# Re-spacing of the early expert-row dot products among the vector engine's projection, attention and output steps

A Trainium2 kernel in raw Bass, reviewed for correctness before it was run.

## The reference

~~~python
import math
import jax, jax.numpy as jnp
from jax import lax
import numpy as np
D_MODEL = 1024
BATCH = 1
SEQ = 512
DEPTH = 1
DEC_BATCH = 1
DEC_SEQ = 512
PAST_LEN = 128
GRID_W = 64
POOL_WINDOWS = (2, 4, 8, 16)
POOL_GROUP = 128
POOL_WIDTH = POOL_GROUP * len(POOL_WINDOWS)
N_HEADS = 8
N_KV_HEADS = 2
HEAD_DIM = 64
Q_WIDTH = N_HEADS * HEAD_DIM
KV_WIDTH = N_KV_HEADS * HEAD_DIM
ROPE_THETA = 10000.0
Q_BLOCK = 128
IN_WIDTH = POOL_WIDTH + Q_WIDTH + 2 * KV_WIDTH + 2 * D_MODEL
N_KEYS = 128
N_EXPERTS = N_KEYS * N_KEYS
PEER_HEADS = 8
PEER_QDIM = 256
PEER_HALF = PEER_QDIM // 2
PEER_TOPK = 16
TOKEN_CHUNK = 128
EPS = 1e-6
kernel_name = "hybrid_pool_gqa_peer_encoder"
def rmsnorm(x, g):
    xf = x.astype(jnp.float32)
    r = lax.rsqrt(jnp.mean(xf * xf, axis=-1, keepdims=True) + EPS)
    return (xf * r).astype(x.dtype) * g
def pool_mixer(p, pool_w, pool_scale):
    B, T, _ = p.shape
    t = jnp.arange(T)
    outs = []
    for gi, w in enumerate(POOL_WINDOWS):
        xg = p[..., gi * POOL_GROUP:(gi + 1) * POOL_GROUP].astype(jnp.float32)
        cs = jnp.concatenate([jnp.zeros((B, 1, POOL_GROUP), jnp.float32), jnp.cumsum(xg, axis=1)], axis=1)
        lo = jnp.clip(t - w // 2, 0, T)
        hi = jnp.clip(t + w - w // 2, 0, T)
        cnt = (hi - lo).astype(jnp.float32)[None, :, None]
        mean = (jnp.take(cs, hi, axis=1) - jnp.take(cs, lo, axis=1)) / cnt
        outs.append(mean - xg)
    pooled = jnp.stack(outs, axis=2).astype(p.dtype)
    mixed = jnp.einsum('btgc,gcd->btgd', pooled, pool_w).reshape(B, T, POOL_WIDTH)
    return mixed * pool_scale
def axial_rope(x, rows, cols):
    half = HEAD_DIM // 2
    quarter = half // 2
    inv_freq = ROPE_THETA ** (-jnp.arange(quarter, dtype=jnp.float32) / quarter)
    def rot(xs, pos):
        ang = pos.astype(jnp.float32)[:, None] * inv_freq
        cos = jnp.cos(ang)[:, None, :]
        sin = jnp.sin(ang)[:, None, :]
        a = xs[..., :quarter].astype(jnp.float32)
        b = xs[..., quarter:].astype(jnp.float32)
        return jnp.concatenate([a * cos - b * sin, b * cos + a * sin], axis=-1)
    out = jnp.concatenate([rot(x[..., :half], rows), rot(x[..., half:], cols)], axis=-1)
    return out.astype(x.dtype)
def gqa_attention(q, k, v):
    B, T = q.shape[0], q.shape[1]
    nb = T // Q_BLOCK
    grp = N_HEADS // N_KV_HEADS
    qb = q.reshape(B, nb, Q_BLOCK, N_KV_HEADS, grp, HEAD_DIM).transpose(1, 0, 2, 3, 4, 5)
    scale = HEAD_DIM ** -0.5
    def block(qblk):
        s = jnp.einsum('bqkgd,bskd->bkgqs', qblk, k).astype(jnp.float32) * scale
        pr = jax.nn.softmax(s, axis=-1).astype(v.dtype)
        return jnp.einsum('bkgqs,bskd->bqkgd', pr, v)
    o = lax.map(block, qb)
    return o.transpose(1, 0, 2, 3, 4, 5).reshape(B, T, Q_WIDTH)
def peer(h, w_query, sub_keys, expert_u, expert_v):
    B, T, D = h.shape
    n = B * T
    hc = h.reshape(n // TOKEN_CHUNK, TOKEN_CHUNK, D)
    def chunk(xc):
        C = xc.shape[0]
        q = (xc @ w_query).reshape(C, PEER_HEADS, 2, PEER_HALF)
        s = jnp.einsum('chpd,hpkd->chpk', q, sub_keys).astype(jnp.float32)
        sv, si = lax.top_k(s, PEER_TOPK)
        cand = (sv[:, :, 0, :, None] + sv[:, :, 1, None, :]).reshape(C, PEER_HEADS, PEER_TOPK * PEER_TOPK)
        cidx = (si[:, :, 0, :, None] * N_KEYS + si[:, :, 1, None, :]).reshape(C, PEER_HEADS, PEER_TOPK * PEER_TOPK)
        top_s, pos = lax.top_k(cand, PEER_TOPK)
        idx = jnp.take_along_axis(cidx, pos, axis=-1)
        gate = jax.nn.softmax(top_s, axis=-1).astype(xc.dtype)
        u = expert_u[idx]
        a = jnp.einsum('cd,chkd->chk', xc, u)
        hid = jax.nn.gelu(a, approximate=False) * gate
        return jnp.einsum('chk,chkd->cd', hid, expert_v[idx])
    return lax.map(chunk, hc).reshape(B, T, D)
def encoder_layer(x, g_mix, w_in, pool_w, pool_scale, q_norm, k_norm, w_pool_out, w_attn_out, w_out,
                  g_ffn, w_query, sub_keys, expert_u, expert_v):
    B, T, _ = x.shape
    ROWS = T // GRID_W
    rows = jnp.repeat(jnp.arange(ROWS), GRID_W)
    cols = jnp.tile(jnp.arange(GRID_W), ROWS)
    h = rmsnorm(x, g_mix)
    z = h @ w_in
    o1 = POOL_WIDTH
    o2 = o1 + Q_WIDTH
    o3 = o2 + KV_WIDTH
    o4 = o3 + KV_WIDTH
    o5 = o4 + D_MODEL
    p = z[..., :o1]
    q = z[..., o1:o2].reshape(B, T, N_HEADS, HEAD_DIM)
    k = z[..., o2:o3].reshape(B, T, N_KV_HEADS, HEAD_DIM)
    v = z[..., o3:o4].reshape(B, T, N_KV_HEADS, HEAD_DIM)
    gate_pool = jax.nn.sigmoid(z[..., o4:o5])
    gate_attn = jax.nn.sigmoid(z[..., o5:])
    pool_branch = pool_mixer(p, pool_w, pool_scale) @ w_pool_out
    q = axial_rope(rmsnorm(q, q_norm), rows, cols)
    k = axial_rope(rmsnorm(k, k_norm), rows, cols)
    attn_branch = gqa_attention(q, k, v) @ w_attn_out
    merged = gate_pool * pool_branch + gate_attn * attn_branch
    x = x + merged @ w_out
    x = x + peer(rmsnorm(x, g_ffn), w_query, sub_keys, expert_u, expert_v)
    return x
def trunk(x, g_mix, w_in, pool_w, pool_scale, q_norm, k_norm, w_pool_out, w_attn_out, w_out,
          g_ffn, w_query, sub_keys, expert_u, expert_v, g_final):
    for l in range(DEPTH):
        x = encoder_layer(x, g_mix[l], w_in[l], pool_w[l], pool_scale[l], q_norm[l], k_norm[l],
                          w_pool_out[l], w_attn_out[l], w_out[l], g_ffn[l], w_query[l], sub_keys[l],
                          expert_u[l], expert_v[l])
    return rmsnorm(x, g_final)
def setup_inputs(seed: int = 0) -> dict:
    key = jax.random.key(seed)
    ks = jax.random.split(key, 17)
    f32 = jnp.float32
    nrm = lambda k, shape: jax.random.normal(k, shape, f32)
    return {
        "x_prompt": nrm(ks[0], (BATCH, SEQ, D_MODEL)),
        "x_sample": nrm(ks[1], (DEC_BATCH, DEC_SEQ, D_MODEL)),
        "g_mix": 1.0 + 0.05 * nrm(ks[2], (DEPTH, D_MODEL)),
        "w_in": nrm(ks[3], (DEPTH, D_MODEL, IN_WIDTH)) * D_MODEL ** -0.5,
        "pool_w": nrm(ks[4], (DEPTH, len(POOL_WINDOWS), POOL_GROUP, POOL_GROUP)) * POOL_GROUP ** -0.5,
        "pool_scale": 1.0 + 0.1 * nrm(ks[5], (DEPTH, POOL_WIDTH)),
        "q_norm": 1.0 + 0.05 * nrm(ks[6], (DEPTH, HEAD_DIM)),
        "k_norm": 1.0 + 0.05 * nrm(ks[7], (DEPTH, HEAD_DIM)),
        "w_pool_out": nrm(ks[8], (DEPTH, POOL_WIDTH, D_MODEL)) * POOL_WIDTH ** -0.5,
        "w_attn_out": nrm(ks[9], (DEPTH, Q_WIDTH, D_MODEL)) * Q_WIDTH ** -0.5,
        "w_out": nrm(ks[10], (DEPTH, D_MODEL, D_MODEL)) * D_MODEL ** -0.5,
        "g_ffn": 1.0 + 0.05 * nrm(ks[11], (DEPTH, D_MODEL)),
        "w_query": nrm(ks[12], (DEPTH, D_MODEL, PEER_HEADS * PEER_QDIM)) * D_MODEL ** -0.5,
        "sub_keys": nrm(ks[13], (DEPTH, PEER_HEADS, 2, N_KEYS, PEER_HALF)) * PEER_HALF ** -0.5,
        "expert_u": nrm(ks[14], (DEPTH, N_EXPERTS, D_MODEL)) * D_MODEL ** -0.5,
        "expert_v": nrm(ks[15], (DEPTH, N_EXPERTS, D_MODEL)) * 0.25,
        "g_final": 1.0 + 0.05 * nrm(ks[16], (D_MODEL,)),
    }
def reference(x_prompt, x_sample, g_mix, w_in, pool_w, pool_scale, q_norm, k_norm, w_pool_out, w_attn_out,
              w_out, g_ffn, w_query, sub_keys, expert_u, expert_v, g_final):
    y_prompt = trunk(x_prompt, g_mix, w_in, pool_w, pool_scale, q_norm, k_norm, w_pool_out, w_attn_out,
                     w_out, g_ffn, w_query, sub_keys, expert_u, expert_v, g_final)
    y_sample = trunk(x_sample, g_mix, w_in, pool_w, pool_scale, q_norm, k_norm, w_pool_out, w_attn_out,
                     w_out, g_ffn, w_query, sub_keys, expert_u, expert_v, g_final)
    return (y_prompt, y_sample)
_drawn_inputs = setup_inputs
def setup_inputs(seed=0):
    import zlib
    import numpy as np
    out = dict(_drawn_inputs(seed))
    spreads = {}
    factors = {'q_norm': 8.0, 'k_norm': 8.0}
    for name, (base, spread) in spreads.items():
        noise = np.random.default_rng([zlib.crc32(name.encode()), seed]).standard_normal(out[name].shape)
        drawn = base * np.exp(spread * noise) if base else spread * noise
        out[name] = __import__('jax').numpy.asarray(drawn.astype(out[name].dtype))
    for name, factor in factors.items():
        out[name] = (out[name] * factor).astype(out[name].dtype)
    return out
~~~

## The kernel before

This version passed the check below.

Parts that the change does not touch are left out, as marked.

~~~python
from contextlib import ExitStack
import concourse.bass as bass
from concourse import mybir
ALU = mybir.AluOpType
ACT = mybir.ActivationFunctionType
AX = mybir.AxisListType
F32 = mybir.dt.float32
U32 = mybir.dt.uint32
P = 128
BATCHES = 2
T = 512
D = 1024
TT = T // P
KD = D // P
WINDOWS = (2, 4, 8, 16)
GROUPS = len(WINDOWS)
HEADS, KV_HEADS, HD = 8, 2, 64
PAIRS = HEADS // KV_HEADS
POOL_W, Q_W, KV_W = GROUPS * P, HEADS * HD, KV_HEADS * HD
QKV_W = Q_W + 2 * KV_W
QK_HEADS = HEADS + KV_HEADS
GRID_W = 64
ROPE_THETA = 10000.0
PEER_HEADS, N_KEYS, TOPK = 8, 128, 16
HALVES = 2 * PEER_HEADS
EPS = 1e-6
CHUNK = 256
LOWEST = -3.0e38
CAND_RUNS = []
CAND = 0
# ... lines 31 to 37 left out
EDGE = 8
BAND_W = 3 * P + 2 * EDGE
BANKS = 6
WSLOTS = 4
RING = 12
FIRST_RING = 8
SLOTS = PEER_HEADS * TOPK
GROUP_OF = ((0, (0, 1)), (0, (2, 3)), (1, (0, 1, 2, 3)))
FIRST_GROUP, LAST_GROUP = (0, 2), (1, 2)
TILES_BEFORE = [sum(len(tiles) for _, tiles in GROUP_OF[:g]) for g in range(len(GROUP_OF) + 1)]
GATHERED = ((0, 0), (0, 1), (1, 0), (1, 1), (1, 2))
DENSE = ((0, 2), (0, 3), (1, 3))
DENSE_T = len(DENSE) * P
EARLY = 2
MERGED = ((0, 0), (0, 1), (0, 2), (0, 3), (1, 3), (1, 0), (1, 1), (1, 2))
FINISHED = ((0, 0), (0, 1), (1, 0), (1, 1), (1, 2), (0, 2), (0, 3), (1, 3))
ORDER = [(what, k, s) for what, k in (("u", 0), ("v", 0), ("u", 1), ("v", 1)) for s in range(SLOTS)]
ORDER += [(what, k, s) for what in "uv" for k in range(EARLY, len(GATHERED)) for s in range(SLOTS)]
ROW = {key: n for n, key in enumerate(ORDER)}
LATER_SLOTS = (8, 9, 10, 11, 0, 1, 2, 3, 4, 5, 6, 7)
SLOT_OF = [n % FIRST_RING if n < SLOTS else LATER_SLOTS[(n - SLOTS) % RING] for n in range(len(ORDER))]
TURN_OF = [SLOT_OF[:n].count(SLOT_OF[n]) for n in range(len(ORDER))]
DOTS_AT = (0, SLOTS, 2 * SLOTS, 3 * SLOTS, 0)
AGAIN = (3, 4)
TOKENS_EACH = 4
W_JOBS = DENSE_T // TOKENS_EACH
JOBS_PER_TILE = P // TOKENS_EACH
BLOCK = 16
BLOCKS = DENSE_T // BLOCK
JOBS_PER_BLOCK = BLOCK // TOKENS_EACH
UNIT_COLS = 8
UNITS = N_KEYS // UNIT_COLS
PLACES = 2
COL_SLOTS = 4
QUARTERS = 4
QUAD_ROWS = P // QUARTERS
QUADS = SLOTS // QUARTERS
SUM_BUFS = 4
SUM_W = 2 * QUAD_ROWS - 1
SEGMENTS = (
    (0, {**{("p", c, tp): 1 for c in range(2) for tp in range(2)}, ("pooled",): 2, ("mixed",): 2,
         **{("gate_pool", d): 2 for d in range(KD)}, **{("pool_out", d): 1 for d in range(KD)}}),
    (1, {**{("query", c, step): 1 for c in range(1, KD) for step in range(4) if step != 2 or c in (2, 3, 4, 5, 6)},
         **{("w", n): 1 for n in range(65, 83, 3)}}))
SUMS_OF, SUM_FIRST, SUM_LAST, SUM_BASE = {}, [], [], []
_done, _all = [0] * EARLY, 0
for _n, (_k, _table) in enumerate(SEGMENTS):
    SUM_FIRST.append(_done[_k])
# ... lines 86 to 90 left out
    SUM_LAST.append(_done[_k] - 1)
assert _done == [QUADS] * EARLY
ROWS_FIRST = 10
LATE_ROWS = (len(GATHERED) - EARLY) * 2 * SLOTS
ROWS_BY = [min(LATE_ROWS, ROWS_FIRST + (j + 1) * (LATE_ROWS - ROWS_FIRST) // (N_KEYS - 3)) for j in range(N_KEYS)]
PIECE = 2
PIECES = {2: (3, 0), 3: (0, 0), 4: (3, 2), 5: (0, 2), 6: (3, 4)}
PARTS_AT = {2: 1, 3: 2, 0: 4, 1: 9}
PARTS_SENT = {0: PEER_HEADS // PIECE - 1, EARLY: 2}
MERGE_AT = {1: (2, PARTS_SENT[EARLY] * PIECE), 9: (3, 0), 26: (4, 0)}
AGAIN_AT = {3: 3, 5: 4}
GATE_EXP_AT = {10: 2, 20: 3, 37: 4}
SOFTMAX_AT = {20: 2, 40: 3, 60: 4}
GELU_AT = {24: 2, 46: 3, 67: 4}
WEIGH_AT = {28: 2, 50: 3, 72: 4}
FINISH_AT = {32: 0, 36: 1, 90: 2, 111: 3}
STORE_LATER = 3
# ... lines 108 to 110 left out
STEPS_BEFORE = [HEADS * n for n in TILES_BEFORE]
# ... lines 112 to 114 left out
BOTH = [(2 * tp, 2 * tp + 1) for tp in range(TT // 2)]
def jobs_of(g):
# ... lines 117 to 133 left out
    for d in range(KD):
        yield (g, "pool_out", d), (g, "pool_out", d // 4)
    if g == FIRST_GROUP[b]:
        for gg in range(g, LAST_GROUP[b] + 1):
# ... lines 138 to 152 left out
    for c in range(KD // 2):
        for d in (2 * c, 2 * c + 1):
            yield (g, "gate_attn", d), (g, "gate_attn", c)
        for d in (2 * c, 2 * c + 1):
            yield (g, "attn_out", d), (g, "attn_out", d // 4)
    if g == LAST_GROUP[1]:
        yield (g, "ids", 1), None
# ... lines 160 to 179 left out
CHOSEN_AFTER = 2
# ... lines 181 to 184 left out
JOB, CHUNKS, LAST_JOB = {}, [], {}
# ... lines 186 to 197 left out
def encoder_kernel(nc, x_prompt, x_sample, w_in, pool_w, w_pool_out, w_attn_out, w_out, w_query,
# ... lines 199 to 202 left out
    with ctx:
        def sb(name, shape, dt=F32):
            return ctx.enter_context(nc.sbuf_tensor(name, shape, dt))
        def sem(name):
            return ctx.enter_context(nc.semaphore(name))
        def sems(name, n):
            return [sem(f"{name}{i}") for i in range(n)]
        banks = [ctx.enter_context(nc.psum_tensor(f"bank{i}", [P, 512], F32)) for i in range(BANKS)]
        o_banks = [ctx.enter_context(nc.psum_tensor(f"o_bank{i}", [P, PAIRS, P], F32)) for i in range(2)]
# ... lines 212 to 216 left out
        h2 = sb("h2", [P, TT, D])
        ring = sb("ring", [P, FIRST_RING, D])
        region_p = sb("region_p", [P, TT * POOL_W + GROUPS * T])
        region_q = sb("region_q", [P, TT * QKV_W + 2 * QK_HEADS * HD])
# ... lines 221 to 300 left out
        def ring_row(n):
            slot = SLOT_OF[n]
            return ring[:, slot, :] if slot < FIRST_RING else spare[slot - FIRST_RING]
        h2_late = (h2[:, 0, :], h2[:, 1, :], h2[:, 0, :], h2[:, 1, :], consts[:, 0:D])
        def x1_last(b, t):
            return h2[:, t - EARLY, :] if b == 0 and t >= EARLY else x1s[b][:, t, :]
        x1_dram = nc.dram_tensor("x1_late", (P, EARLY * D), F32, kind="Internal").ap()
        h2t_dram = nc.dram_tensor("h2_late", (P, KD, EARLY * P), F32, kind="Internal").ap()
# ... lines 309 to 311 left out
        def chosen(d):
            b, t = DENSE[d]
            return idx_f[:, b, t, :], chosen_j[:, d, :], gate[:, b, t, :]
        ids_f = idx_f[:, 1, EARLY, :]
        def turned_ids(k):
            return idx[:, 1, k * SLOTS:(k + 1) * SLOTS]
# ... lines 318 to 322 left out
        weight_dram = nc.dram_tensor("expert_weights", (P, UNITS, BLOCKS, UNIT_COLS * BLOCK), F32, kind="Internal").ap()
# ... lines 324 to 326 left out
        UNIT = UNIT_COLS * DENSE_T
# ... lines 328 to 388 left out
        def _(sp):
# ... lines 390 to 406 left out
            for g in range(len(GROUP_OF)):
                for n, chunk in enumerate(chunk_order(g)):
# ... lines 409 to 413 left out
                    if name in w_in_cols:
                        at0 = w_in_cols[name] + c * CHUNK
                        src = w_in[:, at0:at0 + CHUNK].rearrange("(k p) n -> p k n", p=P)
                        dst = dst.rearrange("p (k n) -> p k n", k=KD)
                    elif name == "pool_out":
                        src = w_pool_out[:, c * 512:(c + 1) * 512].rearrange("(g p) n -> p g n", p=P)
                        dst = dst.rearrange("p (g n) -> p g n", g=GROUPS)
                    elif name == "attn_out":
                        dst = dst.rearrange("p (j n) -> p j n", j=PAIRS)
                        for half in range(KV_HEADS):
# ... lines 424 to 478 left out
            for j in range(COL_SLOTS, N_KEYS):
# ... lines 480 to 484 left out
                if j == X1_BACK_AT:
                    sp.wait_ge(x1_spilled, 16)
                    all_used(sp, ("u", len(GATHERED) - 1))
                    sp.dma_start(h2[:, 0:EARLY, :].rearrange("p a d -> p (a d)"), x1_dram).then_inc(x1_back, 16)
                load_column(j)
        FIRST_ALL, CONSTS_ALL = 2 * 16, 7 * 16
        def chunk_landed(eng, chunk):
            m = CHUNKS.index(chunk)
            count = 0
            for n in range(m % WSLOTS, m + 1, WSLOTS):
                count += 2 if CHUNKS[n][1] == "attn_out" else 1
            eng.wait_ge(w_loaded[m % WSLOTS], 16 * count)
            return m % WSLOTS
        @block.tensor
        def _(pe):
# ... lines 500 to 530 left out
            def sum_rows(*key):
# ... lines 532 to 537 left out
                for r in quads:
                    rows = [ROW["v", k, QUARTERS * r + q] for q in range(QUARTERS)]
                    for n in rows:
                        landed(pe, n)
                    pe.wait_ge(sum_w_ready, SUM_BASE[part] + r - SUM_FIRST[part] + 1)
                    for half in range(2):
                        for q, n in enumerate(rows):
                            ins = nc.tensor.matmul(sums[half][q * QUAD_ROWS:(q + 1) * QUAD_ROWS, :],
                                                   sum_ws[part][:, r % SUM_BUFS, q,
# ... lines 547 to 632 left out
            def attention(g):
# ... lines 634 to 636 left out
                def scores(m):
# ... lines 638 to 643 left out
                    for half in range(KV_HEADS):
                        rows = slice(half * HD, (half + 1) * HD)
                        ins = nc.tensor.matmul(pair[half][:], qTs[g][rows, j, (t - t0) * P:(t - t0 + 1) * P],
                                               kTs[b][rows, :], start=True, stop=True)
                        done(ins, g, "s", 2 * m + half)
                def values(m):
# ... lines 650 to 672 left out
            for g, (b, tiles) in enumerate(GROUP_OF):
# ... lines 674 to 685 left out
                for d in range(KD):
                    feature_major((g, "pool_out", d), (g, "pool_out", d // 4), mixedTs[b], d % 4 * P, GROUPS)
                    if g == FIRST_GROUP[1]:
                        sum_rows("pool_out", d)
                if g == FIRST_GROUP[b]:
                    pe.wait_ge(roped, TT * (b + 1))
# ... lines 692 to 700 left out
                for c in range(KD // 2):
# ... lines 702 to 706 left out
                    for d in (2 * c, 2 * c + 1):
                        feature_major((g, "attn_out", d), (g, "attn_out", d // 4), attnT, d % 4 * P, PAIRS)
                if g == LAST_GROUP[1]:
                    turn_ids(g, 1)
# ... lines 711 to 791 left out
        def _(act):
# ... lines 793 to 822 left out
            def weigh_until(part, last):
                k = SEGMENTS[part][0]
                last = min(last, SUM_LAST[part] + 1)
                for r in range(prepared[part], last):
                    if r == SUM_FIRST[part]:
# ... lines 828 to 881 left out
            def pool_gates(g):
# ... lines 883 to 886 left out
                if g == FIRST_GROUP[1]:
                    for d in range(KD):
                        filled(act, g, "pool_out", d)
                        weigh_sums("pool_out", d)
            def attention(g):
                b = GROUP_OF[g][0]
# ... lines 893 to 1035 left out
            def finish(n):
# ... lines 1037 to 1039 left out
                else:
                    k = GATHERED.index((b, t))
                    if k < EARLY:
                        act.wait_ge(sums_added, max(part for part in range(len(SEGMENTS)) if SEGMENTS[part][0] == k) + 1)
                    else:
# ... lines 1045 to 1101 left out
        def _(pool):
            for n, (what, k, s) in enumerate(ORDER):
                b, t = GATHERED[k]
                turned = what == "v" and k < EARLY
                if turned and s == 0:
                    pool.wait_ge(ids_turned, k + 1)
# ... lines 1108 to 1125 left out
        def _(dve):
# ... lines 1127 to 1135 left out
            def link(ins):
                step(ins)
                sync()
            dotted = [0]
            def dot(count):
                for d in range(dotted[0], dotted[0] + count):
                    k, s = divmod(d, SLOTS)
                    n = ROW["u", k, s]
                    landed(dve, n)
                    row = ring_row(n)
                    nc.vector.tensor_tensor_reduce(row, row, h2_late[k], 1.0, 0.0, ALU.mult, ALU.add,
                                                   dots[:, DOTS_AT[k] + s:DOTS_AT[k] + s + 1]).then_inc(
                                                       slot_used[SLOT_OF[n]], 1)
                dotted[0] += count
            added = [EARLY * SLOTS]
            def add(count):
                for d in range(added[0], added[0] + count):
# ... lines 1153 to 1162 left out
                added[0] += count
            def rows(count):
                dots_left = min(count, len(GATHERED) * SLOTS - dotted[0])
                dot(dots_left)
                add(count - dots_left)
            def norm1(b):
                dve.wait_ge(std_ready, b + 1)
                link(nc.vector.reciprocal(stat[:, 0, :], stat[:, 0, :]))
                for t in range(TT):
                    nc.vector.tensor_scalar(xas[b][:, t, :], xas[b][:, t, :], stat[:, 0, t:t + 1], None,
                                            ALU.mult).then_inc(xr_ready, 1)
            def square_heads(b, rows=0):
                if b == 0:
                    dve.wait_ge(consts_loaded, CONSTS_ALL)
                for t in range(TT):
                    if t % 2 == 0:
                        for c in range(2):
                            moved(dve, FIRST_GROUP[b], "q", c, t // 2)
                        moved(dve, FIRST_GROUP[b], "kv", t // 2)
                    dot(rows)
                    qk = qkv[b][:, t, 0:Q_W + KV_W]
                    link(nc.vector.tensor_tensor(rope1, qk, qk, ALU.mult))
                    link(nc.vector.tensor_reduce(head_stat[:, t, :], rope1.rearrange("p (h d) -> p h d", d=HD),
                                                 AX.X, ALU.add))
                dve.sem_inc(head_sq_ready, 1)
            def rotate(b, rows=0):
                dve.wait_ge(head_std_ready, b + 1)
                link(nc.vector.reciprocal(head_stat[:], head_stat[:]))
                for t in range(TT):
                    dot(rows)
                    heads = qkv[b][:, t, 0:Q_W + KV_W].rearrange("p (h d) -> p h d", d=HD)
                    r1, r2 = (r.rearrange("p (h d) -> p h d", d=HD) for r in (rope1, rope2))
                    link(nc.vector.tensor_tensor(r1, heads, head_stat[:, t, :].unsqueeze(2).to_broadcast(
                        [P, QK_HEADS, HD]), ALU.mult))
                    step(nc.vector.tensor_tensor(heads[:, 0:HEADS, :], r1[:, 0:HEADS, :],
                                                 qk_norm_sb[:, 0:1, :].to_broadcast([P, HEADS, HD]), ALU.mult))
                    link(nc.vector.tensor_tensor(heads[:, HEADS:, :], r1[:, HEADS:, :],
                                                 qk_norm_sb[:, 1:2, :].to_broadcast([P, KV_HEADS, HD]), ALU.mult))
                    step(nc.vector.tensor_tensor(r1, heads, rope[:, t, 0:1, :].to_broadcast([P, QK_HEADS, HD]),
                                                 ALU.mult))
                    for q in range(2):
                        src = heads.rearrange("p h (a q d) -> p h a q d", a=2, q=2)[:, :, :, 1 - q, :]
                        dst = r2.rearrange("p h (a q d) -> p h a q d", a=2, q=2)[:, :, :, q, :]
                        sin = rope[:, t, 1:2, :].rearrange("p o (a q d) -> p o a q d", a=2, q=2)[:, :, :, q, :]
                        step(nc.vector.tensor_tensor(dst, src, sin.to_broadcast([P, QK_HEADS, 2, HD // 4]), ALU.mult))
                    sync()
                    pairs = qkv[b][:, t, 0:Q_W].rearrange("p (j a d) -> p a j d", j=PAIRS, d=HD)
                    for half in range(KV_HEADS):
                        hs = slice(half * PAIRS, (half + 1) * PAIRS)
                        step(nc.vector.tensor_tensor(pairs[:, half], r1[:, hs, :], r2[:, hs, :], ALU.add))
                    link(nc.vector.tensor_tensor(heads[:, HEADS:, :], r1[:, HEADS:, :], r2[:, HEADS:, :], ALU.add))
                    dve.sem_inc(roped, 1)
            def pool_out(g, rows=0):
                cols = token_cols(g)
                merged = mergeds[GROUP_OF[g][0]]
                for d in range(KD):
                    dot(rows)
                    bank = filled(dve, g, "pool_out", d)
                    nc.vector.tensor_tensor(merged[:, d, cols], merged[:, d, cols],
                                            bank[:, 0:cols.stop - cols.start],
                                            ALU.mult).then_inc(frees(g, "pool_out", d), 1)
            def row_max(g, i):
                bank = filled(dve, g, "s", i)
                if i >= 4:
                    dve.wait_ge(exp_ready, STEPS_BEFORE[g] + i - 3)
                nc.vector.tensor_reduce(neg_max[:, i % 4:i % 4 + 1], bank[:], AX.X, ALU.max,
                                        negate=True).then_inc(max_ready, 1)
            def invert_sum(g, i):
                dve.wait_ge(exp_ready, STEPS_BEFORE[g] + i + 1)
                total = prob_sum[:, i % 4:i % 4 + 1]
                nc.vector.reciprocal(total, total).then_inc(frees(g, "s", i), 1)
                if g == 0:
                    moved(dve, g, "s", i)
                    nc.vector.tensor_scalar(probs[0][:, i % 4, :], probs[0][:, i % 4, :], total,
                                            None, ALU.mult).then_inc(probs_ready, 1)
            def attention(g, rows=0):
                n = len(attention_steps(g))
                row_max(g, 0)
                row_max(g, 1)
                for i in range(0, n, 2):
                    invert_sum(g, i)
                    invert_sum(g, i + 1)
                    if i == 0 and g:
                        softmax(g - 1)
                    dot(rows)
                    if i + 2 < n:
                        row_max(g, i + 2)
                        row_max(g, i + 3)
                    dot(rows)
            def attn_out_step(g, d):
                cols = token_cols(g)
                merged = mergeds[GROUP_OF[g][0]]
                moved(dve, g, "gate_attn", d)
                bank = filled(dve, g, "attn_out", d)
                a = gate_attn[:, d % 2, cols]
                nc.vector.tensor_tensor(a, a, bank[:, 0:cols.stop - cols.start],
                                        ALU.mult).then_inc(frees(g, "attn_out", d), 1)
                moved(dve, g, "attn_out", d)
                nc.vector.tensor_tensor(merged[:, d, cols], merged[:, d, cols], a, ALU.add).then_inc(merged_ready, 1)
            def attn_out(g, rows=0):
                if g == LAST_GROUP[0]:
                    turn_ids(g, 0)
                for d in range(KD):
                    dot(rows)
                    attn_out_step(g, d)
            def zero_sums(part):
                dve.wait_ge(merged_ready, KD * (part + 2))
                nc.vector.memset(sum_places[part], 0.0).then_inc(sum_w_zeroed, 1)
            def turn_ids(g, k):
                bank = filled(dve, g, "ids", k)
                nc.vector.tensor_copy(turned_ids(k), bank[:, 0:SLOTS]).then_inc(frees(g, "ids", k), 1)
                moved(dve, g, "ids", k)
                dve.sem_inc(ids_turned, 1)
            def out_steps(g):
                b = GROUP_OF[g][0]
                dve.wait_ge(res_loaded, 16 * (g + 1))
                for c in range(D // CHUNK):
                    for tp in tile_pairs(g):
                        bank = filled(dve, g, "out", c, tp)
                        x = x1s[b][:, tp[0]:tp[-1] + 1, c * CHUNK:(c + 1) * CHUNK]
                        nc.vector.tensor_tensor(x, x, bank[:, 0:len(tp) * CHUNK].rearrange("p (t n) -> p t n", n=CHUNK),
                                                ALU.add).then_inc(frees(g, "out", c, tp), 1)
                        if (c, tp) != (D // CHUNK - 1, tile_pairs(g)[-1]):
                            yield
            def out(g, rows=0):
                for _ in out_steps(g):
                    dot(rows)
            def norm2(g):
                b, tiles = GROUP_OF[g]
                if g == 0:
                    dve.wait_ge(g_loaded, 16)
                st = stat[:, 1, tiles[0]:tiles[-1] + 1]
                dve.wait_ge(squared, D // CHUNK * TILES_BEFORE[g + 1])
                nc.vector.tensor_reduce(st, square_sum[:, tiles[0]:tiles[-1] + 1, :], AX.X,
                                        ALU.add).then_inc(squares_added, 1)
                dve.wait_ge(std2_ready, g + 1)
                link(nc.vector.reciprocal(st, st))
                for half, ready in enumerate((h2_half, h2_ready)):
                    cols = slice(half * D // 2, (half + 1) * D // 2)
                    for t in tiles:
                        nc.vector.scalar_tensor_tensor(out=h2_to_turn(b, t)[:, cols], in0=x1s[b][:, t, cols],
                                                       scalar=stat[:, 1, t:t + 1], in1=g_row[:, cols], op0=ALU.mult,
                                                       op1=ALU.mult).then_inc(ready, 1)
            def norm2_again(k):
                b, t = GATHERED[k]
                if k == len(GATHERED) - 1:
                    filled(dve, LAST_GROUP[1], "w", W_JOBS - 2)
                    filled(dve, LAST_GROUP[1], "w", W_JOBS - 1)
                nc.vector.scalar_tensor_tensor(out=h2_late[k], in0=x1s[b][:, t, :], scalar=stat[:, 1, t:t + 1],
                                               in1=g_row[:], op0=ALU.mult, op1=ALU.mult).then_inc(h2_ready, 1)
                dve.wait_ge(h2_ready, TILES_BEFORE[-1] + AGAIN.index(k) + 1)
            def top_halves(g, hp, only=None):
                moved(dve, g, "keys", hp)
                s = score[:, hp % 4]
                of_group = GROUP_OF[g][1]
                tiles = [(of_group.index(t), t) for t in only or of_group]
                ns = {n: step(nc.vector.max(best[:, t, hp, 0:8], s[:, n, :])) for n, t in tiles}
                for n, t in tiles:
                    after(ns[n])
                    ns[n] = step(nc.vector.max_index(best_at[:, t, hp, 0:8], best[:, t, hp, 0:8], s[:, n, :]))
                for n, t in tiles:
                    after(ns[n])
                    ns[n] = step(nc.vector.match_replace(s[:, n, :], best[:, t, hp, 0:8], s[:, n, :], LOWEST))
                for n, t in tiles:
                    after(ns[n])
                    ns[n] = step(nc.vector.max(best[:, t, hp, 8:16], s[:, n, :]))
                for n, t in tiles:
                    after(ns[n])
                    ins = nc.vector.max_index(best_at[:, t, hp, 8:16], best[:, t, hp, 8:16], s[:, n, :])
                if only == (TT - 1,):
                    step(ins)
                else:
                    ins.then_inc(halves_done, 1)
            def candidates(out, first, second, count):
                for a, rows, cols, off in CAND_RUNS:
                    dst = out[:, :, off:off + rows * cols]
                    left, right = first[:, :, a:a + rows], second[:, :, 0:cols]
                    if cols == 1:
                        right = right.to_broadcast([P, count, rows])
                    elif rows == 1:
                        left = left.to_broadcast([P, count, cols])
                    else:
                        dst = dst.rearrange("p h (a b) -> p h a b", b=cols)
                        left = left.unsqueeze(3).to_broadcast([P, count, rows, cols])
                        right = right.unsqueeze(2).to_broadcast([P, count, rows, cols])
                    step(nc.vector.tensor_tensor(dst, left, right, ALU.add))
            def merge_steps(b, t, first=0, last=PEER_HEADS, fine=False):
# ... lines 1350 to 1413 left out
                if whole:
                    ins.then_inc(idx_ready, 1)
                elif (b, t) in (GATHERED[0], GATHERED[EARLY]):
                    ins.then_inc(part_ready, 1)
                else:
                    step(ins)
                if whole and (b, t) in GATHERED[:EARLY]:
                    dve.wait_ge(idx_ready, MERGED.index((b, t)) + 1)
                    nc.vector.tensor_copy(ids_f, idx[:, b, t * SLOTS:(t + 1) * SLOTS]).then_inc(ids_copied, 1)
# ... lines 1423 to 1454 left out
            def column():
                j = columns[0]
                weigh_column()
                rows(ROWS_BY[j] - (ROWS_BY[j - 1] if j else ROWS_FIRST))
                if j in AGAIN_AT:
                    norm2_again(AGAIN_AT[j])
# ... lines 1461 to 1473 left out
                k = SEGMENTS[part][0]
                b, t = GATHERED[k]
                for q in range(QUARTERS):
                    used(dve, ROW["v", k, QUARTERS * SUM_LAST[part] + q])
                for half in range(2):
                    x = x1s[b][:, t, half * 512:(half + 1) * 512]
                    n = step(nc.vector.tensor_tensor(x, x, sums[half], ALU.add))
                after(n)
                dve.sem_inc(sums_added, 1)
            def split_ids(d):
                b, t = DENSE[d]
                if d:
                    filled(dve, LAST_GROUP[1], "chosen", d - 1)
                ids = idx[:, b, t * SLOTS:(t + 1) * SLOTS]
                part_u = chosen_j[:, d, :].bitcast(U32)
                for a, (op, imm) in enumerate(((ALU.logical_shift_right, 7), (ALU.bitwise_and, N_KEYS - 1))):
                    link(nc.vector.tensor_scalar(part_u, ids, imm, None, op))
                    link(nc.vector.tensor_copy(parts[:, a, :], part_u))
                dve.sem_inc(parts_ready, 1)
            def one_hots(n):
                d, first = n // JOBS_PER_TILE, n % JOBS_PER_TILE * TOKENS_EACH
                if first == 0:
                    moved(dve, LAST_GROUP[1], "chosen", d)
                if n >= 2:
                    filled(dve, LAST_GROUP[1], "w", n - 2)
                i, j, w = chosen(d)
                at1 = n % 2 * TOKENS_EACH
                step(nc.vector.tensor_tensor(one_hot_i[:, at1:at1 + TOKENS_EACH, :],
                                             iota[:].unsqueeze(1).to_broadcast([P, TOKENS_EACH, N_KEYS]),
                                             i[:, first:first + TOKENS_EACH].unsqueeze(2).to_broadcast(
                                                 [P, TOKENS_EACH, N_KEYS]), ALU.is_equal))
                for r in range(by_vector(n)):
                    col = slice(first + r, first + r + 1)
                    last = step(nc.vector.tensor_scalar(one_hot_j[:, at1 + r, :], iota[:], j[:, col], w[:, col],
                                                        ALU.is_equal, ALU.mult))
                after(last)
                dve.sem_inc(one_hot_ready, 1)
            def add_dense():
                dve.wait_ge(x1_back, 16)
                for d, (b, t) in enumerate(DENSE):
                    if d < len(DENSE) - 1:
                        dve.wait_ge(tile_done, d + 1)
                    else:
                        dve.wait_ge(col_added, N_KEYS)
                    for n in range(2):
                        x = x1_last(b, t)[:, n * 512:(n + 1) * 512]
                        last = step(nc.vector.tensor_tensor(x, x, dense_out[2 * d + n][:], ALU.add))
                    after(last)
                    dve.sem_inc(dense_added, 1)
            def finish(n):
                b, t = FINISHED[n]
                dve.wait_ge(g_loaded, 32)
                dve.wait_ge(std3_ready, n + 1)
                st = last_stat[:, n:n + 1]
                link(nc.vector.reciprocal(st, st))
                nc.vector.scalar_tensor_tensor(out=x1_last(b, t), in0=x1_last(b, t), scalar=st,
                                               in1=g_row[:], op0=ALU.mult, op1=ALU.mult).then_inc(y_ready, 1)
            step(nc.vector.memset(eps[:], EPS))
            norm1(0)
            square_heads(0)
            rotate(0)
            pool_out(0)
            attention(0)
            attn_out(0)
            out(0)
            norm2(0)
            for hp in range(HALVES):
                top_halves(0, hp)
                if hp % (2 * PIECE) == 2 * PIECE - 1:
                    merge(0, 0, first=hp // 2 + 1 - PIECE, last=hp // 2 + 1)
            pool_out(1, 4)
            attention(1, 1)
            attn_out(1, 3)
            zero_sums(0)
            dot(4)
            out(1, 3)
            norm2(1)
            dot(4)
            for hp in range(HALVES):
                top_halves(1, hp)
                dot(2)
                if hp == HALVES - 6:
                    norm1(1)
            dot(SLOTS - dotted[0])
            weigh(0)
            square_heads(1)
            merge(0, 1)
            rotate(1)
            merge(0, 2)
            merge(0, 3)
            pool_out(2)
            add_sums(0)
            attention(2, 1)
            softmax(2)
            softmax(3)
            split_ids(0)
            attn_out(2, 7)
            zero_sums(1)
            turn_ids(2, 1)
            out(2, 3)
            norm2(2)
            dot(6)
            piece = iter(())
            for c in range(HALVES // 2):
                for step_ in range(4):
                    if c == 0:
                        dot(min(4, EARLY * SLOTS - dotted[0]))
                    for n in early_weights(c, step_):
                        one_hots(n)
                    if c and step_ < 2:
                        top_halves(2, 2 * c - 2 + step_)
                    if step_ == 2 and c in PIECES:
                        t, first = PIECES[c]
                        piece = merge_steps(1, t, first, first + PIECE, fine=True)
                    for _ in zip(range(PARTS_AT[step_]), piece):
                        pass
                if c == 0:
                    weigh(1)
                if c == CHOSEN_AFTER - 1:
                    split_ids(1)
            for hp in (HALVES - 2, HALVES - 1):
                top_halves(2, hp, (TT - 1,))
            merge(1, TT - 1, first=PEER_HEADS - PIECE)
            split_ids(2)
            softmax(4)
            rest = tuple(range(TT - 1))
            top_halves(2, HALVES - 2, rest)
            for n in range(2 * JOBS_PER_TILE, W_JOBS):
                one_hots(n)
                if n == 2 * JOBS_PER_TILE + 3:
                    top_halves(2, HALVES - 1, rest)
                if n == W_JOBS - 2:
                    add_sums(1)
            rows(ROWS_FIRST)
            while columns[0] < N_KEYS:
                if columns[0] in MERGE_AT:
                    k, first = MERGE_AT[columns[0]]
                    merge(*GATHERED[k], column, first)
                else:
                    column()
            finish(len(FINISH_AT))
            add_dense()
            for n in range(len(FINISH_AT) + 1, len(FINISHED)):
                finish(n)
def shape_constants(np):
    band = np.zeros((P, GROUPS, BAND_W), np.float32)
    s, t = np.arange(T)[:, None], np.arange(T)[None, :]
    for g, w in enumerate(WINDOWS):
        lo, hi = np.clip(t - w // 2, 0, T), np.clip(t + w - w // 2, 0, T)
        m = ((s >= lo) & (s < hi)) / (hi - lo).astype(np.float32) - (s == t)
        for kind, tile in enumerate((0, 1, TT - 1)):
            band[:, g, kind * P:(kind + 1) * P] = m[tile * P:(tile + 1) * P, tile * P:(tile + 1) * P]
        band[:, g, 3 * P:3 * P + EDGE] = m[0:P, P:P + EDGE]
        band[:, g, 3 * P + EDGE:] = m[P:2 * P, P - EDGE:P]
    quarter = HD // 4
    inv = np.float32(ROPE_THETA) ** (-np.arange(quarter, dtype=np.float32) / np.float32(quarter))
    rope = np.zeros((P, TT, 2, 2, 2, quarter), np.float32)
    tok = np.arange(T).reshape(TT, P).T
    for axis, pos in enumerate((tok // GRID_W, tok % GRID_W)):
        ang = pos.astype(np.float32)[:, :, None] * inv.astype(np.float32)
        rope[:, :, 0, axis] = np.cos(ang)[:, :, None]
        rope[:, :, 1, axis, 0] = -np.sin(ang)
        rope[:, :, 1, axis, 1] = np.sin(ang)
    iota = np.broadcast_to(np.arange(P, dtype=np.float32), (P, P))
    return {"ident_c": np.eye(P, dtype=np.float32), "band_c": band,
            "rope_c": rope.reshape(P, TT, 2, HD), "iota_c": np.ascontiguousarray(iota)}
def kernel(**inputs):
    import numpy as np
    import concourse.bacc as bacc
    from concourse.bass_utils import run_bass_kernel_spmd
    a = {k: np.asarray(v) for k, v in inputs.items()}
    columns = lambda v, n: np.ascontiguousarray(v.reshape(n, P).T)
    arrays = {
        "x_prompt": a["x_prompt"], "x_sample": a["x_sample"], "w_in": a["w_in"][0], "pool_w": a["pool_w"][0],
        "w_pool_out": a["w_pool_out"][0], "w_attn_out": a["w_attn_out"][0], "w_out": a["w_out"][0],
        "w_query": a["w_query"][0],
        "keysT": a["sub_keys"][0].reshape(HALVES * N_KEYS, P).T,
# ... lines 1651 to 1658 left out
    for name, v in arrays.items():
        v = np.ascontiguousarray(v)
        given[f"in_{name}"] = v
        args.append(nc.dram_tensor(f"in_{name}", v.shape, mybir.dt.from_np(v.dtype), kind="ExternalInput").ap())
    for n in range(BATCHES):
        args.append(nc.dram_tensor(f"out_{n}", (1, T, D), F32, kind="ExternalOutput").ap())
# ... lines 1665 to 1668 left out
~~~

## The change

The vector engine interleaves the `u`-row dot products of the first two gathered tiles with its other work, so that gathers and dots hide under the matmul phases. This version takes one full ring of rows before `pool_out(1)` and leaves that phase free of dots. In `attn_out` it puts the dots after each step, so the PSUM banks are drained first. The counts in `attn_out(2)`, `out(2)`, the block after `norm2(2)` and the first query column are rebalanced to finish the same 128 rows per tile.

~~~diff
--- before.py
+++ after.py
@@ -1262,10 +1262,11 @@
             def attn_out(g, rows=0):
                 if g == LAST_GROUP[0]:
                     turn_ids(g, 0)
                 for d in range(KD):
-                    dot(rows)
                     attn_out_step(g, d)
+                    if d < KD - 1:
+                        dot(rows)
             def zero_sums(part):
                 dve.wait_ge(merged_ready, KD * (part + 2))
                 nc.vector.memset(sum_places[part], 0.0).then_inc(sum_w_zeroed, 1)
             def turn_ids(g, k):
@@ -1540,9 +1541,10 @@
             for hp in range(HALVES):
                 top_halves(0, hp)
                 if hp % (2 * PIECE) == 2 * PIECE - 1:
                     merge(0, 0, first=hp // 2 + 1 - PIECE, last=hp // 2 + 1)
-            pool_out(1, 4)
+            dot(FIRST_RING)
+            pool_out(1)
             attention(1, 1)
             attn_out(1, 3)
             zero_sums(0)
             dot(4)
@@ -1566,19 +1568,19 @@
             attention(2, 1)
             softmax(2)
             softmax(3)
             split_ids(0)
-            attn_out(2, 7)
+            attn_out(2, 6)
             zero_sums(1)
             turn_ids(2, 1)
-            out(2, 3)
+            out(2, 4)
             norm2(2)
-            dot(6)
+            dot(8)
             piece = iter(())
             for c in range(HALVES // 2):
                 for step_ in range(4):
                     if c == 0:
-                        dot(min(4, EARLY * SLOTS - dotted[0]))
+                        dot(min(5, EARLY * SLOTS - dotted[0]))
                     for n in early_weights(c, step_):
                         one_hots(n)
                     if c and step_ < 2:
                         top_halves(2, 2 * c - 2 + step_)
~~~

## The check

The check is the build for the chip, then a run in the instruction-level simulator with its race detector on. The run must end, and the outputs must be finite and agree with the reference within bounds. The ways it can end:

A. it passes
B. a data race: two accesses to the same memory (SBUF, PSUM or DRAM) that nothing orders, a PSUM bank conflict among them
C. a semaphore race: a wait that different increments can meet, or an increment or clear that is not ordered with a wait and can change what the wait sees
D. deadlock or hang: instructions wait on each other for ever, whether the build finds the cycle, the simulator stops, or the run times out
E. NaN or inf turns up in an output or on the way
F. wrong values: finite, but they differ from the reference by more than the check allows
G. a read of memory that was never written or still holds another tile's data, or an access out of bounds
H. the build refuses the kernel: no space, an operand or instruction that the hardware rules do not allow, or a check of the builder such as low-precision accumulation
I. the chip stops the program with an error

## The review, before the run

Only the vector engine's program order changes. The gather order, ring slots, turns, banks and the other engines' programs are as before. The questions are whether every dot is still taken before its consumer, and whether a moved dot removes an ordering or closes a cycle.

**Tile 0 count.** `dot(FIRST_RING)` gives 8. `attention(1, 1)` has 16 steps, so 8 trips of two dots, reaching 24. `attn_out(1, 3)` now gives 7·3, reaching 45. `dot(4)` reaches 49, `out(1, 3)` with three yields 58, `dot(4)` 62, and sixteen `dot(2)` 94. `dot(SLOTS - dotted[0])` takes the remaining 34, so 128 precede `weigh(0)`, as before.

**Tile 1 count.** This is where the least trust belongs, because the remainder is capped by `min(5, EARLY * SLOTS - dotted[0])`. `attention(2, 1)` takes 128 to 160. `attn_out(2, 6)` adds 42, reaching 202. `out(2, 4)` has 4 chunks by 2 pairs, so 7 yields, reaching 230. `dot(8)` reaches 238. The four steps of `c == 0` take 5, 5, 5 and 3, ending at exactly 256 before `weigh(1)`. The old plan ended in the same step (243, then 4, 4, 4, 1). `rows(ROWS_FIRST)` starts from 256 as before.

**Deadlock, early dots.** Rows 4 to 7 are the only ones dotted earlier than before, now ahead of `pool_out(1)` step 0. They are the first turn of slots 4 to 7, so they need no `slot_used`. Their ids lie in the first two heads, merged well before. Rows 0 to 3 were already awaited at this point.

**Deadlock, later dots.** Every other dot moves later or stays. Intermediate `slot_used` increments feed the gather queue. A `u0` gather needs only ids and an earlier dot. A `u1` gather needs an earlier dot or a `v0` sum, and the tensor engine issues all `v0` sums before attention of group 2. `v1` waits for `turn_ids(2, 1)`, but it sits behind `u1` in the queue and no `u1` dot needs it. Running `attn_out_step` before its dots only frees banks sooner.

**Ring reuse.** Each dot waits with `landed(dve, n)` and releases with `.then_inc(slot_used[SLOT_OF[n]], 1)`. Later dots delay the refill and cannot let it overtake. Rows placed in `spare` start after an equal or later vector position than before.

**Dot operands.** `h2_late[0]` and `h2_late[1]` must survive until their last dot. Old dots of tile 0 already ran after `norm2(1)`, and old dots of tile 1 after `norm2(2)`, so those writes do not touch them. The columns of `dots` are disjoint over the same interval.

**Lost implicit ordering.** A dot's wait can carry a vector–gather–vector round trip, and `pool_out(1)` no longer has one.
- `softmax(0)` still follows `invert_sum`, whose `exp_ready` wait depends on a `row_max` issued after the merge. The merge itself waits on `idx_ready`.
- The scalar engine's write of `merged` before `pool_out` was never ordered through gathers. Groups 0 and 2 run that phase without dots.
- `attn_out_step` waits for `gate_attn`, for its bank, and for its own product through `moved(dve, g, "attn_out", d)`. Group 0 already runs it back to back.
- `zero_sums` waits on `merged_ready` at 16 and 24, which is unchanged.
- `add_sums(0)` waits explicitly for the last `v` quad.

**Semaphores.** Each semaphore gets the same total increments. Per-slot turns remain chained by the gather, so no wait gains a second way to be met.

**Shapes, numerics, build.** The instructions, operands and arithmetic are the same, only moved. No new memory is read and no bank is added.

The remaining doubt is an omitted line that waits on a partial dot count. Nothing shown does so.

Chances: A 93%, B 2%, C 1%, D 2%, E 0.3%, F 0.7%, G 0.5%, H 0.3%, I 0.2%.

Forecast: A

## The result

The version passed the check. It also gave the right result on a Trainium2 chip.

## An earlier try

An earlier version of this change deadlocked:

~~~text
DeadlockException: Deadlock detected!
simulate(): machine quiescent with 6 timeline(s) still parked — deadlock:
  core 0 I-10671: parked on SemWait { wait: SyncWait { sync_type: semaphore, id: 180, ant_name: Some("slot_used8"), wait_mode: sem_ge_imm, wait_value: Some(22), wait_reg: None }, receive_overhead_ns: 8 }
  core 0 I-17769: parked on SemWait { wait: SyncWait { sync_type: semaphore, id: 185, ant_name: Some("gelu_ready"), wait_mode: sem_ge_imm, wait_value: Some(2), wait_reg: None }, receive_overhead_ns: 7 }
  core 0 I-17771: parked on DeviceAcquire { device: Engine { engine: DVE, component: WAIT_STAGE }, role: OTHER, parts: DeviceParts { mask: 65535, mode: 0 } }
  core 0 I-257: parked on SemWait { wait: SyncWait { sync_type: semaphore, id: 100, ant_name: Some("bank_filled0"), wait_mode: sem_ge_imm, wait_value: Some(71), wait_reg: None }, receive_overhead_ns: 0 }
  core 0 I-4494: parked on SemWait { wait: SyncWait { sync_type: semaphore, id: 186, ant_name: Some("weighed"), wait_mode: sem_ge_imm, wait_value: Some(2), wait_reg: None }, receive_overhead_ns: 12 }
[cut]
~~~

From that version to this one:

~~~diff
--- before.py
+++ after.py
@@ -1568,24 +1568,24 @@
             attention(2, 1)
             softmax(2)
             softmax(3)
             split_ids(0)
             attn_out(2, 6)
             zero_sums(1)
             turn_ids(2, 1)
             out(2, 4)
             norm2(2)
-            dot(6)
+            dot(8)
             piece = iter(())
             for c in range(HALVES // 2):
                 for step_ in range(4):
                     if c == 0:
-                        dot(min(4, EARLY * SLOTS - dotted[0]))
+                        dot(min(5, EARLY * SLOTS - dotted[0]))
                     for n in early_weights(c, step_):
                         one_hots(n)
                     if c and step_ < 2:
                         top_halves(2, 2 * c - 2 + step_)
                     if step_ == 2 and c in PIECES:
                         t, first = PIECES[c]
                         piece = merge_steps(1, t, first, first + PIECE, fine=True)
                     for _ in zip(range(PARTS_AT[step_]), piece):
                         pass
~~~

## Which parts matter

Each of these was run through the same check:

- the change without its part at lines 1266 to 1268 (from `dot(rows)`) of the kernel before: passed the check
- the change without its part at lines 1544 to 1544 (from `pool_out(1, 4)`) of the kernel before: passed the check
- the change without its part at lines 1570 to 1575 (from `attn_out(2, 7)`) of the kernel before: passed the check

## Why

The change moves only vector-engine dots. It needs all 128 rows of each early tile to be dotted before that tile's `weigh`.

**Tile 1, the tight place.** The vector engine starts at 128 dots.
- `attention(2, 1)` has 16 trips of two dots, giving 160.
- `attn_out(2, 6)` runs its dots only when `d < KD - 1`, so 7 calls give 202.
- `out(2, 4)` has 8 steps and 7 yields, giving 230, and `dot(8)` gives 238.
- `min(5, EARLY * SLOTS - dotted[0])` adds 5, 5, 5 and 3. That is 256, in front of `weigh(1)`, with room for two more.

**The earlier try decides this.** It had the same `attn_out(2, 6)` and `out(2, 4)`, but `dot(6)` and a cap of 4. That is 236 + 16 = 252, four short. In vector order `weigh(1)` comes first, and the next dots are in `rows(ROWS_FIRST)`, much later.

The tool shows a wait for `gelu_ready` at 2, and just behind it an instruction parked on the DVE wait stage. Both are consistent with the vector engine standing at `weigh(1)`. If the scalar engine's gelu needs all of tile 1's dots (its lines are left out), the missing four sit behind the very wait they must satisfy.

The parked `slot_used8` >= 22 fits the count, if the gather of a row waits for its `TURN_OF` (the gather's lines are left out). Later rows use slot 8 every 12 rows from row 128, so the row with `TURN_OF` 22 is 128 + 264 = 392, a `v1` row. The occupant before it is row 380, slot 124 of `u1`, which is dot 128 + 124 = 252. That is exactly the first dot the earlier try left out.

**The parts left out agree.**
- With the old `attn_out` order, 8 calls give 48 there. The count reaches 244 before the capped steps, then 5, 5 and 2.
- With the old lines 1570 to 1575, seven calls of 7 and seven yields of 3, then 6, reach 236. The cap of 5 lies outside that part, and four fives make exactly 256, with no room left.
- With `pool_out(1, 4)` back, tile 0 only shifts, because `dot(SLOTS - dotted[0])` takes whatever remains.

All three passed. Keeping the old cap of 4 was not run; 238 + 16 = 254 would leave two dots behind `weigh(1)`.

**Tile 0.** `dot(FIRST_RING)` needs rows 0 to 7, the first turn of slots 0 to 7, so no refill is needed. The later calls reach 94, and the remainder call closes at 128 before `weigh(0)`. A fixed number there in place of the remainder could fall short as above.

**Ring and banks.** Each dot waits with `landed(dve, n)` and releases its own slot, so in the ring a later dot holds back the refill of its slot; it also holds back whatever reads `dots`. In `attn_out_step`, `moved(dve, g, "attn_out", d)` still stands between the product and the add. No dot ever stood there.

**Not settled.** The bodies of `weigh` and the scalar engine's gelu are not visible, and the deadlock list is cut. The engines behind `weighed` and `bank_filled0` are therefore not identified. No timing is shown, so whether the re-spacing helped is open.

## On a chip

This version gave the right result on a Trainium2 chip, so the simulator pass is backed by a run. The Trainium skill's page "VectorE: DVE Perf Modes" says program order alone does not make a same-engine read after write safe; the `moved(dve, g, "attn_out", d)` between product and add looks like the wait against that hazard there, though its body is left out. Nothing shown says how the chip's timing changed.

## The review in hindsight

The forecast was right, and the step that decided it was the tile 1 count: "ending at exactly 256 before `weigh(1)`". The review put its least trust in the capped remainder, and that is where the earlier try had failed, by four dots.

One weakness is real. The opening asks whether every dot is still taken before its consumer, and the counts answer that, but the deadlock and ring paragraphs weigh later dots against the gather queue and the banks. Lateness is safe only up to the consumer. The review never said what a shortfall would do: `rows(ROWS_FIRST)` would take the missing dots, but it stands after `weigh(1)` on the same engine. It also gave the old and new totals without the room left, three dots before and two now.

## What to carry to other kernels

When work is re-spaced among fixed counts, add up every call to the consumer and state the room left, including what a cap such as `min(5, ...)` can still absorb. Work that slips past its consumer on the same in-order engine becomes a deadlock if the consumer waits for it, as four missing dots did here; if nothing waits for it, the consumer can read data that is not there yet. A parked wait's value can often be turned back into a row and a trip, which checks the count. Changing one count in such a chain calls for counting the whole chain again, because each number relies on the others.
